# A change to a kernel

A Trainium2 kernel in raw Bass. Each change is traced through the code before it is run; then its result is given, and at the end why.

## The inputs

From the reference program:

~~~python
D_MODEL = 1024
BATCH = 1
SEQ = 512
DEPTH = 1
HEAD_DIM = 64
A_HEADS = 6
A_BRANCHES = ((128, 1), (512, 4), (2048, 16))
B_HEADS = 4
B_KEY_DIM = 32
B_VAL_DIM = 64
B_GATE_RANK = 16
B_GATE_TAU = 16.0
B_CHUNK = 16
C_HEADS = 6
C_BLOCK = 256
C_TOPK = 3
C_QCHUNK = 16
REL_BUCKETS = 32
REL_MAX_DIST = 2048
D_FF = 4 * D_MODEL
EPS = 1e-6
NEG_INF = -1e30
A_WIDTH = A_HEADS * HEAD_DIM
B_QK = B_HEADS * B_KEY_DIM
B_WIDTH = B_HEADS * B_VAL_DIM
C_WIDTH = C_HEADS * HEAD_DIM
MIX_WIDTH = A_WIDTH + B_WIDTH + C_WIDTH
IN_SIZES = (A_WIDTH, A_WIDTH, A_WIDTH, B_QK, B_QK, B_WIDTH, B_WIDTH, B_GATE_RANK, C_WIDTH, C_WIDTH, C_WIDTH)
IN_WIDTH = sum(IN_SIZES)
D_RNN = 1280
RNN_BLOCK = 64
N_RNN_BLOCKS = D_RNN // RNN_BLOCK
CONV_WIDTH = 4
LRU_C = 8.0
N_HEADS_MLA = 16
QK_NOPE = 64
QK_ROPE = 32
V_HEAD = 64
Q_LORA = 384
KV_LORA = 256
ROPE_THETA = 10000.0
Q_BLOCK = 128
D_FF_2 = 2816
FFN_CONV = 3
D_IN = D_RNN + Q_LORA + KV_LORA + QK_ROPE + 2 * D_MODEL
def setup_inputs(seed=0):
    out = dict(first_inputs(seed))
    for name, value in second_inputs(seed + 1).items():
        if name != "x":
            out[name + "_2"] = value
    return out
def setup_inputs(seed=0):
    import zlib
    import numpy as np
    out = dict(_drawn_inputs(seed))
    spreads = {}
    factors = {'norm1_w': 3.622,
     'gla_b_a': 4.137,
     'gla_norm_w': 8.0,
     'norm2_w': 3.366,
     'final_norm_w': 2.829,
     'b_ada_2': 3.409,
     'norm1_g_2': 8.0,
     'conv_b_2': 7.486,
     'b_gate_a_2': 64.0,
     'b_gate_x_2': 64.0,
     'q_norm_g_2': 8.0,
     'w_uq_2': 3.319,
     'kv_norm_g_2': 8.0,
     'norm2_g_2': 8.0,
     'ffn_conv_b_2': 33.593,
     'final_g_2': 7.708}
    for name, (base, spread) in spreads.items():
        noise = np.random.default_rng([zlib.crc32(name.encode()), seed]).standard_normal(out[name].shape)
        drawn = base * np.exp(spread * noise) if base else spread * noise
        out[name] = __import__('jax').numpy.asarray(drawn.astype(out[name].dtype))
    for name, factor in factors.items():
        out[name] = (out[name] * factor).astype(out[name].dtype)
    return out
~~~

## The kernel

This version passes the check below. Parts that the changes do not touch are left out, as marked.

~~~python
import math
from contextlib import ExitStack
import numpy as np
import concourse.bass as bass
from concourse import mybir
F32 = mybir.dt.float32
F32R = mybir.dt.float32r
I32 = mybir.dt.int32
ACT = mybir.ActivationFunctionType
ALU = mybir.AluOpType
AX_X = mybir.AxisListType.X
ds = bass.ds
P = 128
SEQ = 512
D_MODEL = 1024
KT = D_MODEL // P
TB = SEQ // P
# ... lines 18 to 20 left out
HEAD_DIM = 64
# ... lines 22 to 25 left out
A_W, C_W, B_QK, B_W = A_HEADS * HEAD_DIM, C_HEADS * HEAD_DIM, B_HEADS * B_KEY, B_HEADS * B_VAL
# ... lines 27 to 31 left out
PAIRS = (A_HEADS + C_HEADS) // 2
# ... lines 33 to 69 left out
C_IDENT, C_STRIP = 0, P
# ... lines 71 to 76 left out
def shape_constants():
# ... lines 78 to 89 left out
    scale = math.sqrt(HEAD_DIM)
# ... lines 91 to 117 left out
        self.eng, self.sem, self.before, self.k, self.at, self.inside = eng, sem, 0, 0, 0, False
# ... lines 119 to 124 left out
        self.before, self.k, self.at, self.inside = self.before + self.per * rounds, 0, 0, False
# ... lines 126 to 141 left out
def hybrid_stack(nc, io, out):
    Phase.slots = Phase.blocks = 0
    ctx = ExitStack()
    with ctx:
        sems = {}
        def S(name):
            if name not in sems:
                sems[name] = ctx.enter_context(nc.semaphore(name))
            return sems[name]
# ... lines 151 to 161 left out
        actH = keep("actH", [P, KT, SEQ], F32R)
        actL_at = top[0]
        actL = keep("actL", [P, KT, SEQ], F32R)
# ... lines 165 to 176 left out
        astat = keep("astat", [P, 3, 2, TB, 2])
# ... lines 178 to 182 left out
        ident = const[:, C_IDENT:C_IDENT + P]
# ... lines 184 to 195 left out
        bT, qT, kT, Vt, oTok, oSq, Z, vb, kvp, scanned, qs = region([
            ("bT", [P, NB_B, SEQ], F32), ("qT", [P, PAIRS, SEQ], F32), ("kT", [P, PAIRS, SEQ], F32),
            ("Vt", [P, PAIRS, TB, P], F32), ("oTok", [P, TB, B_W], F32),
            ("oSq", [P, TB, B_W], F32), ("Z", [P, 2, 2, SEQ], F32),
            ("vb", [P, 2, GLA_GROUP, SEQ], F32), ("kvp", [P, GLA_GROUP, SEQ], F32), ("scanned", [P, 2, SEQ], F32),
            ("qs", [P, 2, GLA_GROUP, SEQ], F32)])
        vb0 = R + sum(size(t.shape) for t in (bT, qT, kT, Vt, oTok, oSq, Z))
        (LP,) = region([("LP", [P, 2, 2, TB * (TB + 1) // 2 * P], F32)], vb0)
        (PT,) = region([("PT", [P, 2, TB, SEQ], F32)], vb0 + size(vb.shape) + size(kvp.shape) + size(scanned.shape))
# ... lines 205 to 224 left out
            ("LP2", [P, 2, 2, TB * (TB + 1) // 2 * P], F32), ("CSe", [P, SEQ], F32), ("CSo", [P, SEQ], F32),
            ("Vf", [P, SEQ], F32)], rest)
        CS = (CSe, CSo)
        (lat,) = region([("lat", [P, QT + KVT, SEQ], F32)], rest + size(LP2.shape) // 2)
        posb, rotk, rott = region([("posb", [P, SEQ], I32), ("rotk", [P, SEQ], F32), ("rott", [P, SEQ], F32)], rest)
        cg, cv, act2 = region([("cg", [P, 2, SEQ], F32), ("cv", [P, 2, SEQ], F32), ("act2", [P, 2, SEQ], F32)], rest)
        yout, yrow = region([("yout", [P, 2, SEQ], F32), ("yrow", [P, TB, D_MODEL], F32)], rest)
        ps = ctx.enter_context(nc.psum_tensor("ps", [P, 8, SEQ], F32))
        gla_decay, gla_query = ps[:, 4, :], ps[:, 7, :]
        tab_dram = nc.dram_tensor("tab_dram", [2 * PAIRS, TAB], F32, kind="Internal").ap()
        strip_dram = nc.dram_tensor("strip_dram", [2 * PAIRS, P, SEQ], F32, kind="Internal").ap()
        bv_dram = nc.dram_tensor("bv_dram", [B_W, SEQ], F32, kind="Internal").ap()
        gB = Phase(NB_B)
        gQK = Phase(4 * PAIRS // 2)
        gV = Phase(PAIRS)
        gOut = Phase(KT)
        gFF = [(Phase(KT, counted=False), Phase(KT, counted=False)) for _ in range(FF_GROUPS)]
        gX = Phase(RT)
        gGate = Phase(2 * KT, counted=False)
        gLat = Phase(QT + KVT)
        gRope = Phase(1)
        gPR = Phase(KT, RNN_KS)
        gVal = Phase(KVT, counted=False)
        gHead = Phase(N_MLA // 2, counted=False)
        gPM = Phase(KT)
        gOut2 = Phase(KT)
        gUp = Phase(2 * FT, counted=False)
        gDown = Phase(KT, DOWN_KS)
        M_PAIRS = N_MLA // 2
        def m_score_bank(p, i, e):
            return 2 + (2 * TB * p + 2 * i + e) % 3
        def a_score_bank(i, e):
            return 2 * e + i % 2
        def a_bank(p, i, e):
            return 4 + (2 * TB * p + 2 * i + e) % 3
        s_raw = [S("raw0_loaded"), S("raw1_loaded")]
# ... lines 261 to 266 stand in the diff
        slot_base = {}
        total = [0, 0]
        for ph, dmas in ([(gB, 1), (gQK, 1), (gV, 1), (gOut, 3)] + [(g, 1) for pair in gFF for g in pair]
                         + [(gX, 1), (gGate, 1), (gLat, 1), (gRope, 3), (gPR, 1), (gVal, 1), (gHead, 9), (gPM, 1), (gOut2, 1),
                            (gUp, 1), (gDown, 1)]):
            loads[ph] = dmas
            slot_base[ph] = list(total)
            for n in range(ph.nb * len(ph.ks)):
                total[ph.slot(n)] += 16 * dmas
        def landed(ph, j, i=0, per=2):
            slot = ph.slot(j)
            k = len([x for x in range(j + 1) if ph.slot(x) == slot])
            return s_raw[slot], i * (16 * loads[ph] * (per // 2)) + (slot_base[ph][slot] + 16 * loads[ph] * k)
        norms = [("n1", KT, 1, 1), ("n2", KT, 1, 2), ("n3", KT, 0, 2), ("n4", KT, 1, 2), ("nq", QT, 1, 0),
                 ("nkv", KVT, 1, 0), ("n5", KT, 1, 2), ("n6", KT, 0, 2)]
        def N(name, kind, v):
            if kind in ("mean", "power", "spread"):
                name = {"n3": "n4", "n4": "n3"}.get(name, name)
            apart = kind in ("squared", "added")
            if name == "n4" and apart:
                return S("n4_" + kind), v
            for other, tiles, split, running in norms:
                if other == name:
                    return S("norm_" + kind), v
                if other != "n4" or not apart:
                    v += {"root": running == 0, "mean": running > 0, "power": running > 0, "spread": running > 0, "squared": tiles,
                          "added": (tiles - running) * (running > 0), "started": running == 2,
                          "summed": 1 if running else tiles, "done": tiles * (1 - split)}.get(kind, tiles * split)
        FF_SLOTS = 2 * KT
        block = ctx.enter_context(nc.Block())
        @block.sync
        def _(sp):
            def load(n, slot, pieces):
                if not isinstance(n, int) or n >= 2:
                    sp.wait_ge(s_lo, n - 1)
                for dst, src in pieces:
# ... lines 303 to 313 left out
            for h in range(2):
                q = slice(h * D_MODEL // 2, (h + 1) * D_MODEL // 2)
# ... lines 316 to 353 left out
            def gla_values(g, par):
                if not isinstance(g, int) or g >= 2:
                    sp.wait_ge(S("gla_scanned"), GLA_GROUP * g - GLA_GROUP)
                for h in range(B_HEADS):
                    src = bv_dram[ds(h * B_VAL + GLA_GROUP * g, GLA_GROUP), :].rearrange("v t -> (v t)")
                    sp.dma_start(vb[h * B_KEY:(h + 1) * B_KEY, par, :, :].rearrange("p v t -> p (v t)"),
                                 src.unsqueeze(0).to_broadcast([B_KEY, GLA_GROUP * SEQ])
# ... lines 361 to 430 left out
            def rnn_gates(t, par):
                if not isinstance(t, int) or t >= 2:
                    sp.wait_ge(S("rnn_gated"), t - 1)
                for w, bd in ((wga, BDa), (wgx, BDx)):
                    for b in range(2):
                        q = slice(b * RNN_BLOCK, (b + 1) * RNN_BLOCK)
# ... lines 437 to 440 left out
            sp.dma_start(posr[:], io["positions_2"].to_broadcast([P, SEQ])).then_inc(S("reset_loaded"), 16)
# ... lines 442 to 456 left out
            sp.dma_start(posb[:], io["positions_2"].to_broadcast([P, SEQ])).then_inc(S("pos_loaded"), 16)
# ... lines 458 to 497 left out
            y_rows = out[0].rearrange("(t p) d -> p t d", p=P)
            for t in range(TB):
                sp.wait_ge(S(f"rows_scaled{t % 2}"), t // 2 + 1)
                sp.dma_start(y_rows[:, t, :], yrow[:, t, :]).then_inc(S("stored"), 16)
            sp.wait_ge(S("stored"), 16 * TB)
        @block.gpsimd
        def _(pool):
            def low(n, slot, kts=KT):
                pool.wait_ge(s_hi, n + 1)
                nc.gpsimd.tensor_tensor(WL[slot][:, 0:kts, :], Wraw[slot][:, 0:kts, :],
                                        WH[slot][:, 0:kts, :].bitcast(F32), ALU.subtract).then_inc(s_lo, 1)
            def lows(ph, per, rounds, first=0, extra=0):
                def body(i):
                    for j in range(per):
                        low((per + extra) * i + (ph.n0 + first + j), ph.slot(first + j), ph.ks[(first + j) % len(ph.ks)])
                repeat(pool, rounds, body)
            def power(name, at=0):
                pool.wait_ge(*N(name, "mean", 1))
                nc.gpsimd.tensor_tensor(rtok[:, at + 1, :], rtok[:, at, :], half[:], ALU.pow).then_inc(S("norm_power"), 1)
            nc.gpsimd.memset(half[:], -0.5).then_inc(S("half_set"), 1)
            nc.gpsimd.memset(ones[:], 1.0).then_inc(S("ones_set"), 1)
            lows(gB, 2, 1)
            pool.wait_ge(S("half_set"), 1)
            power("n1")
            lows(gB, 2, NB_B // 2 - 1, first=2)
            lows(gB, 1, 1, first=NB_B - 1)
            def gla_products(g, par):
                pool.wait_ge(S(f"gla_values{par}"), 32 * g + (64 - 32 * par))
                for j in range(GLA_GROUP - par):
                    if not isinstance(g, int) or g > 0:
                        pool.wait_ge(S("gla_scanned"), GLA_GROUP * g + (j + 1 - GLA_GROUP))
                    nc.gpsimd.tensor_tensor(kvp[:, j, :], bT[:, 1, :], vb[:, par, j, :], ALU.mult).then_inc(S("gla_kv"), 1)
            lows(gQK, 2, 1)
            def gla_round(i):
                for j in range(2):
                    gla_products(2 * i + j, j)
# ... lines 534 to 547 stand in the diff
            def ff_group(o):
                for gi in range(2):
                    for half in range(2):
                        ph = gFF[gi][half]
                        def body(p, ph=ph):
                            for j in range(2):
                                low(2 * FF_SLOTS * o + 2 * p + (ph.n0 + j), ph.slot(j))
                        if gi or half or o:
                            repeat(pool, KT // 2, body)
                        else:
                            low(ph.n0, ph.slot(0))
                            power("n2")
                            low(ph.n0 + 1, ph.slot(1))
                            repeat(pool, KT // 2 - 1, lambda p: body(p + 1))
            for o in range(FF_GROUPS // 2):
                ff_group(o)
            lows(gX, 1, 1)
            power("n4", 2)
            power("n3")
            lows(gX, 1, 1, first=1)
            pool.wait_ge(S("ada_used"), 1 + 2 * KT * FF_GROUPS)
            nc.gpsimd.memset(BDa[:], 0.0).then_inc(S("bd_cleared"), 1)
            nc.gpsimd.memset(BDx[:], 0.0).then_inc(S("bd_cleared"), 1)
            lows(gX, 2, RT // 2 - 1, first=2)
            lows(gGate, 2, KT)
            lows(gLat, 2, (QT + KVT) // 2)
            lows(gLat, 1, 1, first=QT + KVT - 1)
            lows(gRope, 1, 1)
            lows(gPR, 4, KT // 2)
            lows(gVal, KVT, 1)
            lows(gHead, 2, 1)
            def m_normalize(p, i):
                n, off = (i + 1) * P, i * (i + 1) // 2 * P
                pool.wait_ge(S("m_recip"), TB * p + i + 1)
                nc.gpsimd.tensor_scalar(LP2[:, p % 2, 0, off:off + n], LP2[:, p % 2, 0, off:off + n],
                                        astat[:, 2, p % 2, i, 0:1], None, ALU.mult).then_inc(S("m_normed0"), 1)
# ... lines 584 to 596 left out
        def _(act):
# ... lines 598 to 647 left out
            norm_highs("n1", KT, lambda k: actH[:, k, :])
# ... lines 649 to 663 left out
                  ps[:, gQK.bank(j), :], ACT.Copy).then_inc(s_ev, 1)
            def qk_round(i):
                for j in range(4):
                    high(gQK, 2 + j, 4 * i + (gQK.n0 + 2 + j), landed(gQK, 2 + j, i, 4))
                    qk_evac(i, j)
            repeat(act, PAIRS // 2 - 1, qk_round)
            last = PAIRS // 2 - 1
            for j in range(4):
                if j < 2:
                    high(gQK, 2 + j, 4 * last + gQK.n0 + 2 + j, landed(gQK, 2 + j, last, 4))
                else:
                    high(gV, j - 2, gV.n0 + j - 2, landed(gV, j - 2))
                qk_evac(last, j)
            def values_turned(v):
                act.wait_ge(S("v_turned"), v + 1)
                A(Vt[:, v // 2 + PAIRS // 2 * (v % 2), :, :].rearrange("p t d -> p (t d)"), ps[:, 5 + v % 2, :], ACT.Copy
                  ).then_inc(S("values_turned"), 1)
            def sums_out(b):
                act.wait_ge(S("gla_summed"), (b + 1) * GLA_GROUP * SUM_GROUPS)
                A(T[b][:], ps[:, 2 + b, :], ACT.Copy).then_inc(S("gla_out_of_psum"), 1)
            sums_out(0)
            for v in range(PAIRS):
                if v + 2 < PAIRS:
                    high(gV, v + 2, gV.n0 + v + 2, landed(gV, v + 2))
                act.wait_ge(s_mm, gV.n0 + v + 1)
                if v >= 2:
                    act.wait_ge(S("v_turned"), v - 1)
                A(T[2 + v % 2][:], ps[:, gV.bank(v), :], ACT.Copy).then_inc(s_ev, 1)
                if v:
                    values_turned(v - 1)
            values_turned(PAIRS - 1)
            sums_out(1)
            act.wait_ge(S("gla_ms"), 1)
            A(T[0][:, 0:16], T[0][:, 0:16], ACT.Sqrt, bias=epsc, scale=1.0 / B_VAL).then_inc(S("gla_root"), 1)
            highs(gOut, 2, 1)
            for e in range(2):
# ... lines 700 to 706 stand in the diff
                n, off = (i + 1) * P, i * (i + 1) // 2 * P
                act.wait_ge(S("a_logits"), 2 * TB * p + 2 * i + e + 1)
                A(LP[:, p % 2, e, off:off + n], LP[:, p % 2, e, off:off + n], ACT.Exp,
                  bias=astat[:, 0, p % 2, i, e:e + 1], scale=-1.0, accum_out=astat[:, 1, p % 2, i, e:e + 1]
                  ).then_inc(S("a_exp"), 1)
            def a_turned(p, i):
                act.wait_ge(S("a_turned"), 2 * TB * p + 2 * i + 1)
                A(PT[:, 0, 0:i + 1, i * P:(i + 1) * P],
                  ps[:, a_bank(p, i, 0), 0:(i + 1) * P].rearrange("p (k q) -> p k q", q=P), ACT.Copy
                  ).then_inc(S("a_pt0"), 1)
            def a_step(p):
                for i in range(TB):
# ... lines 719 to 728 stand in the diff
                a_step(p)
            pair_high("a", PAIRS - 1, actH)
            def out_squares(name, ph, next_high):
                def body(i, last=False):
                    for j in range(2):
                        if last and j == 0:
                            next_high(0)
                        elif not last:
                            high(ph, 2 + j, 2 * i + (ph.n0 + 2 + j), landed(ph, 2 + j, i))
                        square(name, 2 * i + j, j, (s_ev, 2 * i + (ph.b0 + j + 1)))
                    if last:
                        next_high(1)
                peeled(act, KT // 2 - 1, body)
                body(KT // 2 - 1, True)
            out_squares("n2", gOut, lambda j: ff_high(gFF[0][0], j, 0, 0))
            norm_highs("n2", KT, lambda k: actH[:, k, :])
            A(cact[:], vec[:, VEC["c_2"]:VEC["c_2"] + KT], ACT.Silu).then_inc(S("c_ready"), 1)
            own.done(A(nsp[:, 1, :], vec[:, VEC["lru_param_2"]:VEC["lru_param_2"] + RT], ACT.Abs))
            A(nsp[:, 1, :], nsp[:, 1, :], ACT.Exp, scale=-1.0).then_inc(S("lru_exp"), 1)
            def relu(ph, o, gi, p, j):
                b = 2 * FF_SLOTS * o + 2 * p + (ph.b0 + j)
                f = 2 * KT * o + 2 * p + (KT * gi + j)
                act.wait_ge(s_mm, 2 * FF_SLOTS * o + 2 * p + (ph.n0 + j + 1))
                if not isinstance(f, int) or f >= 2:
                    act.wait_ge(S("hid_squared"), f - 1)
                A(T[j][:], ps[:, ph.bank(j), :], ACT.Relu).then_inc(s_ev_act, 1)
            def square_high(o, gi, p, j):
                f = 2 * KT * o + 2 * p + (KT * gi + j)
                act.wait_ge(S("hid_squared"), f + 1)
                A(UH[:, ds(2 * p + (KT * gi + j), 1), :].rearrange("p a t -> p (a t)"), T[2 + j][:], ACT.Copy
                  ).then_inc(S("hid_high"), 1)
            s_ev_act = S("hid_relu")
            def ff_group(o):
                for gi in range(2):
                    one, two = gFF[gi]
# ... lines 764 to 799 left out
            norm_highs("n4", KT, lambda k: actH[:, k, :], lambda k: mod[:, k:k + 1])
# ... lines 801 to 869 left out
            norm_highs("nq", QT, lambda k: actH[:, k, :])
            pr_high(2)
            pr_high(3)
            norm_highs("nkv", KVT, lambda k: actH[:, QT + k, :])
# ... lines 874 to 883 left out
            def keys_evac(p):
                for e in range(2):
                    q = slice(NOPE * e, NOPE * (e + 1))
                    act.wait_ge(S("m_k_made"), p + 1)
                    A(Kp[q, e, :], ps[q, 1, :], ACT.Copy).then_inc(S("m_k_ready"), 1)
            def m_exp(p, i, e):
                n, off = (i + 1) * P, i * (i + 1) // 2 * P
                act.wait_ge(S("m_logits"), 2 * TB * p + 2 * i + e + 1)
                A(LP2[:, p % 2, e, off:off + n], LP2[:, p % 2, e, off:off + n], ACT.Exp,
                  bias=astat[:, 0, p % 2, i, e:e + 1], scale=-1.0, accum_out=astat[:, 1, p % 2, i, e:e + 1]
# ... lines 894 to 899 left out
            for p in range(M_PAIRS):
                if p >= 2:
                    pair_high("m", p - 2, UH)
# ... lines 903 to 913 left out
            pair_high("m", M_PAIRS - 2, UH)
            for i in range(TB):
                m_turned(M_PAIRS - 1, i)
            pair_high("m", M_PAIRS - 1, UH)
            def merged_high(p, j):
                act.wait_ge(S("merged"), 2 * p + (j + 1))
                A(actH[:, ds(2 * p + j, 1), :].rearrange("p a t -> p (a t)"), T[j][:], ACT.Copy).then_inc(S("merged_high"), 1)
# ... lines 921 to 932 left out
            norm_highs("n5", KT, lambda k: actH[:, k, :], lambda k: mod[:, 3 * KT + k:3 * KT + k + 1])
# ... lines 934 to 978 left out
        def _(dve):
# ... lines 980 to 1063 left out
            for h in range(2):
                q = slice(h * TAB // 2, (h + 1) * TAB // 2)
                V.scalar_tensor_tensor(tabs[:, q], ps[0:2 * PAIRS, 3 + h, 0:TAB // 2], math.sqrt(HEAD_DIM), maskt[:, q],
                                       ALU.mult, ALU.add).then_inc(S("tabs_ready"), 1)
            norm_parts("n1", KT, lambda k: xT[:, k, :], lambda k: vcol("norm1_w", k), lambda k: actL[:, k, :],
                       lambda k: actH[:, k, :])
# ... lines 1070 to 1109 left out
                    gla_read(g, par, GLA_GROUP - 1)
            peeled(dve, GLA_GROUPS // 2, gla_round)
            for b in range(2):
                dve.wait_ge(S("gla_tokens"), b + 1)
                for t in range(TB):
                    own.done(V.tensor_copy(
                        oTok[:, t, :].rearrange("p (h b u j) -> p b h u j", b=2, u=SUM_GROUPS, j=GLA_GROUP)[:, b],
                        ps[:, 2 + b, t * P:(t + 1) * P].rearrange("p (j u h) -> p h u j", j=GLA_GROUP, u=SUM_GROUPS)))
            own.done(V.tensor_tensor(oSq[:], oTok[:], oTok[:], ALU.mult))
            V.tensor_reduce(T[0][:, 0:TB * B_HEADS], oSq[:].rearrange("p t (h v) -> p (t h) v", v=B_VAL), AX_X, ALU.add
                            ).then_inc(S("gla_ms"), 1)
            dve.wait_ge(S("gla_root"), 1)
            own.done(V.reciprocal(T[0][:, 0:TB * B_HEADS], T[0][:, 0:TB * B_HEADS]))
            V.tensor_tensor(oTok[:].rearrange("p t (h v) -> p (t h) v", v=B_VAL),
                            oTok[:].rearrange("p t (h v) -> p (t h) v", v=B_VAL),
                            T[0][:, 0:TB * B_HEADS].unsqueeze(2).to_broadcast([P, TB * B_HEADS, B_VAL]), ALU.mult
                            ).then_inc(S("gla_normed"), 1)
            for e in range(2):
                dve.wait_ge(S("gla_turned"), e + 1)
                dve.wait_ge(S("gla_silu"), 1)
                dve.wait_ge(S("v_turned"), PAIRS)
                V.scalar_tensor_tensor(T[2 + e][:], ps[:, 5 + e, :], vcol("gla_norm_w", e), bT[:, 4 + e, :], ALU.mult, ALU.mult
                                       ).then_inc(S("gla_out"), 1)
            for e in range(2):
                dve.wait_ge(S("gla_high"), e + 1)
                k = 2 * A_W // P + e
                V.tensor_tensor(actL[:, k, :], T[2 + e][:], actH[:, k, :].bitcast(F32), ALU.subtract
                                ).then_inc(S("gla_low"), 1)
            def pair_low(pre, p, dstL, dstH):
                dve.wait_ge(S(pre + "_high"), p + 1)
                q = lambda t: t[:, ds(p, 1), :].rearrange("p a t -> p (a t)")
                V.tensor_tensor(q(dstL), ps[:, 7, :], q(dstH).bitcast(F32), ALU.subtract).then_inc(S(pre + "_low"), 1)
            SC_A = HEAD_DIM ** -0.5
            def a_logits(p, i, e):
                n, off = (i + 1) * P, i * (i + 1) // 2 * P
                dve.wait_ge(S("a_scored"), 2 * TB * p + 2 * i + e + 1)
# ... lines 1146 to 1158 stand in the diff
                              ps[:, a_bank(p, i, 1), 0:(i + 1) * P].rearrange("p (k q) -> p k q", q=P)
                              ).then_inc(S("a_pt1"), 1)
            def a_step(p):
                if p < PAIRS:
                    dve.wait_ge(S(f"strip_loaded{p % 2}"), 32 * (p // 2 + 1))
                for i in range(TB):
# ... lines 1165 to 1183 stand in the diff
            dve.wait_ge(s_ev, gOut.b0 + KT)
            mean("n2")
            norm_parts("n2", KT, lambda k: xT[:, k, :], lambda k: vcol("norm2_w", k), lambda k: actL[:, k, :],
                       lambda k: actH[:, k, :])
            dve.wait_ge(S("c_ready"), 1)
            sp0, sp1, sp2 = nsp[:, 0, :], nsp[:, 1, :], nsp[:, 2, :]
            dve.wait_ge(S("lru_exp"), 1)
            own.done(V.tensor_scalar(sp0, sp1, 2.0, None, ALU.add))
            own.done(V.reciprocal(sp0, sp0))
            own.done(V.tensor_tensor(sp1, sp1, sp0, ALU.mult))
            own.done(V.tensor_tensor(sp2, sp1, sp1, ALU.mult))
            own.done(V.tensor_scalar(sp0, sp2, 1.0 / LOG_TERMS[0], 1.0 / LOG_TERMS[1], ALU.mult, ALU.add))
            for term in LOG_TERMS[2:]:
                own.done(V.tensor_tensor(sp0, sp0, sp2, ALU.mult))
                own.done(V.tensor_scalar(sp0, sp0, 1.0 / term, None, ALU.add))
            own.done(V.scalar_tensor_tensor(sp1, sp1, 2.0, sp0, ALU.mult, ALU.mult))
            own.done(V.tensor_scalar(sp0, vec[:, VEC["lru_param_2"]:VEC["lru_param_2"] + RT], -1.0, 0.0,
                                     ALU.mult, ALU.max))
            own.done(V.tensor_tensor(sp0, sp0, sp1, ALU.add))
            own.done(V.tensor_scalar(sp0, sp0, -LRU_C, None, ALU.mult))
            def ada_chunk(o, gi, half, p, j, h):
                c = 4 * KT * o + 2 * p + (2 * KT * gi + KT * half + j)
                e = 2 * h + j
                nth = KT * o + (KT // 2 * gi + KT // 4 * half)
                q = (p - h) // 2 if isinstance(p, int) else None
                v = 16 * nth + (16 * q if q is not None else (p - h) * 8) + 16
                dve.wait_ge(S(f"ada_loaded{e}"), v)
                dve.wait_ge(S("ada_used"), c + 1)
                q = adaacc[:, ds(ADA_COLS * (4 * o + 2 * gi + half), ADA_COLS)]
                V.scalar_tensor_tensor(q, wada[:, e, :], cact[:, ds(2 * p + j, 1)], q, ALU.mult, ALU.add
                                       ).then_inc(S("ada_used"), 1)
            def by_two(body):
                return lambda q: (body(2 * q, 0), body(2 * q + 1, 1))
            def ff_group(o):
                for gi in range(2):
                    one, two = gFF[gi]
# ... lines 1220 to 1276 left out
            norm_split("n4", KT, lambda k: xT[:, k, :], lambda k: gainA[:, 0, k:k + 1], lambda k: actL[:, k, :],
                       lambda k: actH[:, k, :], shift=lambda k: mod[:, k:k + 1], bank=4)
# ... lines 1279 to 1367 left out
            own.done(V.reciprocal(rstd[:], rstd[:]))
# ... lines 1369 to 1371 left out
            own.done(V.reciprocal(Vf[:], Vf[:]))
            for k in range(QT):
                low("nq", k, lambda k: actL[:, k, :], lambda k: actH[:, k, :], None)
# ... lines 1375 to 1385 left out
            for k in range(KVT):
                low("nkv", k, lambda k: actL[:, QT + k, :], lambda k: actH[:, QT + k, :], None)
# ... lines 1388 to 1395 left out
            def m_maximum(p, i, e):
                n, off = (i + 1) * P, i * (i + 1) // 2 * P
                dve.wait_ge(S("m_scored"), 2 * TB * p + 2 * i + e + 1)
                V.tensor_tensor_reduce(LP2[:, p % 2, e, off:off + n], ps[:, m_score_bank(p, i, e), 0:n],
                                       strip[:, (TB - 1 - i) * P:SEQ], -(QKD ** -0.5), BIG, ALU.add, ALU.min,
                                       astat[:, 0, p % 2, i, e:e + 1]).then_inc(S("m_logits"), 1)
            def m_recips(p, i):
                n, off = (i + 1) * P, i * (i + 1) // 2 * P
                dve.wait_ge(S("m_exp"), 2 * TB * p + 2 * i + 2)
                V.reciprocal(astat[:, 2, p % 2, i, :], astat[:, 1, p % 2, i, :]).then_inc(S("m_recip"), 1)
                dve.wait_ge(S("m_recip"), TB * p + i + 1)
                V.tensor_scalar(LP2[:, p % 2, 1, off:off + n], LP2[:, p % 2, 1, off:off + n], astat[:, 2, p % 2, i, 1:2], None,
# ... lines 1408 to 1414 left out
            for p in range(M_PAIRS):
                for i in range(TB):
# ... lines 1417 to 1422 left out
                    if i == 1 and p >= 2:
                        pair_low("m", p - 2, UL, UH)
# ... lines 1425 to 1428 left out
            pair_low("m", M_PAIRS - 2, UL, UH)
            for i in range(TB):
                m_turned(M_PAIRS - 1, i)
            pair_low("m", M_PAIRS - 1, UL, UH)
            def pm_round(i):
# ... lines 1434 to 1441 left out
                for j in range(2):
                    m = lambda t: t[:, ds(2 * i + j, 1), :].rearrange("p a t -> p (a t)")
                    dve.wait_ge(S("merged_high"), 2 * i + (j + 1))
                    V.tensor_tensor(m(actL), T[j][:], m(actH).bitcast(F32), ALU.subtract).then_inc(S("merged_low"), 1)
# ... lines 1446 to 1450 left out
            norm_parts("n5", KT, lambda k: xT[:, k, :], lambda k: gainA[:, 1, k:k + 1], lambda k: actL[:, k, :],
                       lambda k: actH[:, k, :], shift=lambda k: mod[:, 3 * KT + k:3 * KT + k + 1])
# ... lines 1453 to 1498 left out
        def _(pe):
            MM = nc.tensor.matmul
            def three(o, wh, wl, ah, al, first, last):
                MM(o, wh, ah, start=first, stop=False)
                MM(o, wh, al, start=False, stop=False)
                return MM(o, wl, ah, start=False, stop=last)
# ... lines 1505 to 1532 left out
            x_in = lambda part, k: (actH, actL)[part][:, k, :]
            def mean_square(name, tiles, bank=2):
                for k in range(tiles):
                    pe.wait_ge(*N(name, "squared", k + 1))
                    MM(ps[:, bank, :], ones[:], T[k % 2][:], start=(k == 0), stop=(k == tiles - 1)
                       ).then_inc(S("norm_summed"), 1)
            def norm_columns(k, bank):
                for t in range(TB):
                    mm = MM(ps[:, bank, t:t + 1], T[k][:, t * P:(t + 1) * P], ones[:, 0:1], start=True, stop=True)
# ... lines 1542 to 1548 left out
            def spread(name, ready, bank=2, at=1):
                pe.wait_ge(*ready)
                for t in range(TB):
                    mm = MM(ps[:, bank, t * P:(t + 1) * P], rtok[:, at, t:t + 1].to_broadcast([P, P]), ident,
                            start=True, stop=True)
                mm.then_inc(S("norm_spread"), 1)
            def keep_clock(n, bank=7):
                for _ in range(n):
                    MM(ps[:, bank, 0:P], ident, ones[:], start=True, stop=True)
# ... lines 1558 to 1581 left out
            for k in range(KT):
# ... lines 1583 to 1585 left out
                for t in range(TB):
                    mm = nc.tensor.transpose(ps[:, 6 + k % 2, t * P:(t + 1) * P], xn[:, t, k * P:(k + 1) * P], ident)
                mm.then_inc(S("x_transposed"), 1)
            pe.wait_ge(S("vec_loaded"), 16 * sum(len(g) for g in VEC_GROUPS))
            for g, (at, n) in enumerate(VEC_ROWS):
                nc.tensor.transpose(ps[:, 2 + g, 0:n], vrows[0:n, g, :], ident[0:n, 0:n]).then_inc(S("vec_transposed"), 1)
# ... lines 1592 to 1596 left out
            for h in range(2):
                mm = MM(ps[0:2 * PAIRS, 3 + h, 0:TAB // 2], relb[:], onehot[:, h * TAB // 2:(h + 1) * TAB // 2],
# ... lines 1599 to 1606 left out
            MM(ps[:, 2, :], wa2[:], bT[0:B_RANK, NB_B - 1, :], start=True, stop=True).then_inc(S("gla_z"), 1)
            def gla_sums(g, par):
                bank, u = 2 + g // SUM_GROUPS, g % SUM_GROUPS
                def after(k):
# ... lines 1611 to 1613 left out
                    for j in range(GLA_GROUP):
                        mm = MM(ps[SUM_ROWS * j:SUM_ROWS * (j + 1), bank, :], headsum(u), qs[:, par, j, :],
# ... lines 1616 to 1618 left out
            def turn_sums(b):
                pe.wait_ge(S("gla_out_of_psum"), b + 1)
                for t in range(TB):
                    mm = nc.tensor.transpose(ps[:, 2 + b, t * P:(t + 1) * P], T[b][:, t * P:(t + 1) * P], ident)
                mm.then_inc(S("gla_tokens"), 1)
            products(gQK, 2, 1, x_in)
            def qk_round(i):
                for j in range(2):
                    block_product(gQK, 2 * i + (gQK.n0 + 2 + j), j, 0, x_in, 0, None, free(2 * i + (gQK.b0 + 2 + j)),
                                  gla_sums(2 * i + j, j))
            for i in range(PAIRS - 1):
                qk_round(i)
            def turn_values(v):
                pe.wait_ge(s_ev, gV.b0 + v + 1)
                if v >= 2:
                    pe.wait_ge(S("values_turned"), v - 1)
                for t in range(TB):
                    q = slice(t * P, (t + 1) * P)
                    mm = nc.tensor.transpose(ps[:, 5 + v % 2, q], T[2 + v % 2][:, q], ident)
                mm.then_inc(S("v_turned"), 1)
            for v in range(PAIRS):
                block_product(gV, gV.n0 + v, v, 0, x_in, 0, None, free(gV.b0 + v), gla_sums(2 * PAIRS - 2 + v, v % 2))
                if v:
                    turn_values(v - 1)
                if v == 1:
                    turn_sums(0)
            turn_values(PAIRS - 1)
            turn_sums(1)
            pe.wait_ge(S("gla_normed"), 1)
            for e in range(2):
                for t in range(TB):
                    mm = nc.tensor.transpose(ps[:, 5 + e, t * P:(t + 1) * P], oTok[:, t, e * P:(e + 1) * P], ident)
                mm.then_inc(S("gla_turned"), 1)
            def a_scores(p, i):
                n = (i + 1) * P
                if p > 0 or i >= 2:
                    pe.wait_ge(S("a_logits"), 2 * TB * p + 2 * i - 2)
                for e in range(2):
                    q = slice(HEAD_DIM * e, HEAD_DIM * (e + 1))
                    MM(ps[:, a_score_bank(i, e), 0:n], qT[q, p, i * P:(i + 1) * P], kT[q, p, 0:n], start=True, stop=True
                       ).then_inc(S("a_scored"), 1)
# ... lines 1660 to 1666 stand in the diff
                        pe.wait_ge(S("a_pt0"), TB * p + i)
                    for k in range(i + 1):
                        mm = nc.tensor.transpose(ps[:, a_bank(p, i, e), k * P:(k + 1) * P],
                                                 LP[:, p % 2, e, off + k * P:off + (k + 1) * P], ident)
                    mm.then_inc(S("a_turned"), 1)
            def a_weigh(p):
                pe.wait_ge(S("a_pt0"), TB * (p + 1))
# ... lines 1674 to 1690 stand in the diff
                    a_turn(p - 1, TB - 1)
            pe.wait_ge(S("values_turned"), PAIRS)
# ... lines 1693 to 1698 stand in the diff
            norm_factors("n2")
            n2 = lambda k: N("n2", "low", k + 1)
            def ada_sums(f):
                pe.wait_ge(S("ada_used"), 1 + KT * (f + 1))
                for m in range(f * ADA_COLS // P, (f + 1) * ADA_COLS // P):
                    mm = MM(ps[:, 3 if f < ADA_LATE else 7, m:m + 1], adaacc[:, m * P:(m + 1) * P], ones[:, 0:1], start=True, stop=True)
                mm.then_inc(S("ada_summed"), 1)
            def ff_group(o):
                for gi in range(2):
                    one, two = gFF[gi]
                    hid = lambda part, k, gi=gi: (UH, UL)[part][:, KT * gi + k, :]
                    blocks = KT * (2 * o + gi)
                    n = 2 * FF_SLOTS * o
                    def first(p, one=one, blocks=blocks, n=n):
                        for j in range(2):
                            block_product(one, 2 * p + (n + one.n0 + j), j, 0, x_in, 0, None,
                                          [(S("hid_relu"), 2 * p + (blocks + j - 1))])
                    pair_product(one, n + one.n0, x_in, n2, lambda j: [(S("x_added"), blocks - 1 + j) if blocks
                                                                       else (s_ev, gOut.b0 + KT - 1 + j)],
                                 lag=KT if blocks else LAG)
                    if blocks and blocks // KT * 2 - 1 < ADA_LATE:
                        ada_sums(blocks // KT * 2 - 1)
                    repeat(pe, KT // 2 - 1, lambda p: first(p + 1))
                    def second(p, two=two, hid=hid, blocks=blocks, n=n):
                        for j in range(2):
                            block_product(two, 2 * p + (n + two.n0 + j), j, 0, hid, 0, None,
                                          [(S("x_added"), 2 * p + (blocks + j - 1))])
                    pair_product(two, n + two.n0, hid, lambda k: (S("hid_low"), blocks + k + 1),
                                 lambda j: [(S("hid_relu"), blocks + KT - 1 + j)])
                    if blocks // KT * 2 < ADA_LATE:
                        ada_sums(blocks // KT * 2)
                    repeat(pe, KT // 2 - 1, lambda p: second(p + 1))
            ff_group(0)
            ff_group(1)
            sum_first("n3")
            sum_first("n4", 4, 4)
# ... lines 1735 to 1744 left out
            def rnn_gate(t, j):
# ... lines 1746 to 1750 left out
                MM(ps[:, 2 + 2 * j, :], BDa[:, j, :], x, start=True, stop=True)
                MM(ps[:, 3 + 2 * j, :], BDx[:, j, :], x, start=True, stop=True).then_inc(S("rnn_gated"), 1)
# ... lines 1753 to 1775 left out
            for k in range(KVT):
                slot = gVal.slot(k)
                pe.wait_ge(s_lo, gVal.n0 + k + 1)
                for b in ((*range(2, 2 * TB), 0, 1), range(2 * TB))[k]:
                    if k == 0 and b == 0:
                        pe.wait_ge(s_ev, gPR.b0 + KT)
                    t = slice(b // 2 * P, (b // 2 + 1) * P)
                    wh, wl = (w[slot][:, b % 2 * TB:(b % 2 + 1) * TB, :].rearrange("p k c -> p (k c)") for w in (WH, WL))
                    MM(ps[:, b, :], actH[:, QT + k, t], wh, start=(k == 0), stop=False)
                    MM(ps[:, b, :], actH[:, QT + k, t], wl, start=False, stop=False)
                    mm = MM(ps[:, b, :], actL[:, QT + k, t], wh, start=False, stop=(k == KVT - 1))
# ... lines 1787 to 1789 left out
            def pair_products(p):
# ... lines 1791 to 1799 left out
                for k in range(QT):
                    mm = three(ps[:, 0, :], wh[:, k, :], wl[:, k, :], actH[:, k, :], actL[:, k, :], k == 0, k == QT - 1)
# ... lines 1802 to 1804 left out
                for k in range(KVT):
                    mm = three(ps[:, 1, :], wh[:, 2 * QT + k, :], wl[:, 2 * QT + k, :], actH[:, QT + k, :], actL[:, QT + k, :],
# ... lines 1807 to 1809 left out
                for k in range(QT):
                    mm = three(ps[:, 0, :], wh[:, QT + k, :], wl[:, QT + k, :], actH[:, k, :], actL[:, k, :],
                               k == 0, k == QT - 1)
                mm.then_inc(s_mm, 1)
            def m_scores(p, i):
                n = (i + 1) * P
                for e in range(2):
# ... lines 1817 to 1819 left out
                    MM(ps[:, m_score_bank(p, i, e), 0:n], Qp[:, e, i * P:(i + 1) * P], Kp[:, e, 0:n], start=True, stop=True
                       ).then_inc(S("m_scored"), 1)
            def m_turn(p, i):
                off = i * (i + 1) // 2 * P
                for e in range(2):
# ... lines 1825 to 1827 left out
                    for k in range(i + 1):
                        mm = nc.tensor.transpose(ps[:, 5 + e, k * P:(k + 1) * P],
                                                 LP2[:, p % 2, e, off + k * P:off + (k + 1) * P], ident)
                    mm.then_inc(S("m_turned"), 1)
            def m_weigh(p):
# ... lines 1833 to 1836 left out
                for k in range(TB):
                    for e in range(2):
                        at = VH * (2 * p + e)
                        mm = MM(ps[VH * e:VH * (e + 1), 7, k * P:SEQ], Vtok[k][:, at:at + VH], PT2[e][:, k, k * P:SEQ],
                                start=(k == 0), stop=(k == TB - 1))
                mm.then_inc(S("m_weighted"), 1)
# ... lines 1843 to 1884 left out
            def turn_rows(k, par):
# ... lines 1886 to 1888 left out
                for t in range(TB):
                    mm = nc.tensor.transpose(ps[:, 4 + par, t * P:(t + 1) * P], yout[:, par, t * P:(t + 1) * P], ident)
# ... lines 1891 to 1929 left out
~~~

## The check

Each version is built for the chip and then run in the instruction-level simulator with its race detector on. The run must end, and the outputs must be finite and agree with the reference within bounds. A version can fail by a data race, a semaphore race, a deadlock, NaN or inf, wrong values, a read of memory that it has not written, or a refusal by the build. The simulator fills memory that was never written with NaN and refuses most reads of bytes that still belong to an earlier tile. The race detector takes semaphore waits and drains, with what follows from them, as order. Queue order serves between TensorE's matmuls and transposes, except in the row-tile case below; on another engine it does not order a compute instruction's write after an earlier compute instruction's read, whatever the distance. It also counts as data races, when nothing orders them, two engines on one PSUM bank and 32-partition quadrant, reads included; two matmuls from different row tiles of one tiling mode into one bank and quadrant; and two Pool instructions in which different Q7 cores both read or both write the same 16 partitions, the cores being counted from each operand's start partition. A wait on an engine's compute instruction covers its earlier compute instructions. Most reads of SBUF or PSUM bytes last written under another tensor's name are refused, padding included.

## Change 1, to the kernel above

~~~diff
--- before.py
+++ after.py
@@ -261,6 +261,7 @@
         s_hi, s_lo = S("weights_high"), S("weights_low")
         s_mm = S("block_multiplied")
         s_ev = S("block_evacuated")
+        a_tokens = oSq[:, 0:2, :].rearrange("p t c -> p (t c)")
         def wcols(name, rows0, kts):
             return io[name][rows0:rows0 + kts * P, :].rearrange("(k p) c -> p k c", p=P)
         loads = {}
@@ -534,14 +535,6 @@
                     low(2 * i + (gQK.n0 + 2 + j), gQK.slot(j))
             peeled(pool, GLA_GROUPS // 2, gla_round)
             lows(gOut, 2, 1)
-            def a_normalize(p, i):
-                n, off = (i + 1) * P, i * (i + 1) // 2 * P
-                pool.wait_ge(S("a_recip"), TB * p + i + 1)
-                nc.gpsimd.tensor_scalar(LP[:, p % 2, 0, off:off + n], LP[:, p % 2, 0, off:off + n],
-                                        astat[:, 2, p % 2, i, 0:1], None, ALU.mult).then_inc(S("a_normed0"), 1)
-            for p in range(PAIRS):
-                for i in range(TB):
-                    a_normalize(p, i)
             pool.wait_ge(S("a_low"), PAIRS)
             nc.gpsimd.memset(adaacc[:], 0.0).then_inc(S("ada_used"), 1)
             lows(gOut, 2, KT // 2 - 1, first=2)
@@ -700,7 +693,7 @@
                 act.wait_ge(S("gla_out"), e + 1)
                 A(actH[:, 2 * A_W // P + e, :], T[2 + e][:], ACT.Copy).then_inc(S("gla_high"), 1)
             def pair_high(pre, p, dst):
-                act.wait_ge(S(pre + "_weighted"), p + 1)
+                act.wait_ge(S(pre + "_turned_back"), p + 1)
                 A(dst[:, ds(p, 1), :].rearrange("p a t -> p (a t)"), ps[:, 7, :], ACT.Copy
                   ).then_inc(S(pre + "_high"), 1)
             def a_exp(p, i, e):
@@ -719,10 +712,10 @@
                     if p < PAIRS:
                         a_exp(p, i, 0)
                         a_exp(p, i, 1)
-                    if p >= 2 and i == 1:
-                        pair_high("a", p - 2, actH)
                     if 1 <= i and 1 <= p:
                         a_turned(p - 1, i - 1)
+                if p >= 2:
+                    pair_high("a", p - 2, actH)
                 if p >= 1:
                     a_turned(p - 1, TB - 1)
             for p in range(PAIRS + 1):
@@ -1146,13 +1139,16 @@
                 V.tensor_tensor_reduce(LP[:, p % 2, e, off:off + n], ps[:, a_score_bank(i, e), 0:n],
                                        Z[:, p % 2, e, (TB - 1 - i) * P:SEQ], -SC_A, BIG, ALU.add, ALU.min,
                                        astat[:, 0, p % 2, i, e:e + 1]).then_inc(S("a_logits"), 1)
-            def a_recips(p, i):
-                dve.wait_ge(S("a_exp"), 2 * TB * p + 2 * i + 2)
-                V.reciprocal(astat[:, 2, p % 2, i, :], astat[:, 1, p % 2, i, :]).then_inc(S("a_recip"), 1)
-                dve.wait_ge(S("a_recip"), TB * p + i + 1)
-                n, off = (i + 1) * P, i * (i + 1) // 2 * P
-                V.tensor_scalar(LP[:, p % 2, 1, off:off + n], LP[:, p % 2, 1, off:off + n], astat[:, 2, p % 2, i, 1:2], None,
-                                ALU.mult).then_inc(S("a_normed1"), 1)
+            def a_recips(p):
+                dve.wait_ge(S("a_exp"), 2 * TB * (p + 1))
+                V.reciprocal(astat[:, 2, p % 2, :, :], astat[:, 1, p % 2, :, :]).then_inc(S("a_recip"), 1)
+            def a_scaled(p):
+                dve.wait_ge(S("a_recip"), p + 1)
+                dve.wait_ge(S("a_weighted"), p + 1)
+                by_head = lambda t: t.rearrange("p (g d) -> p g d", d=HEAD_DIM)
+                V.tensor_tensor(by_head(a_tokens), by_head(ps[:, 7, :]),
+                                astat[:, 2, p % 2, :, :].rearrange("p i e -> p (i e)").unsqueeze(2)
+                                .to_broadcast([P, 2 * TB, HEAD_DIM]), ALU.mult).then_inc(S("a_scaled"), 1)
             def a_turned(p, i):
                 dve.wait_ge(S("a_turned"), 2 * TB * p + 2 * i + 2)
                 V.tensor_copy(PT[:, 1, 0:i + 1, i * P:(i + 1) * P],
@@ -1165,19 +1161,19 @@
                     if p < PAIRS:
                         a_logits(p, i, 0)
                         a_logits(p, i, 1)
+                    if p >= 1 and i == 0:
+                        a_recips(p - 1)
                     if p >= 2 and i == 2:
-                        pair_low("a", p - 2, actL, actH)
-                    if 1 <= i:
-                        if p < PAIRS:
-                            a_recips(p, i - 1)
-                        if p >= 1:
-                            a_turned(p - 1, i - 1)
-                if p < PAIRS:
-                    a_recips(p, TB - 1)
+                        a_scaled(p - 2)
+                    if p >= 1 and i >= 1:
+                        a_turned(p - 1, i - 1)
                 if p >= 1:
                     a_turned(p - 1, TB - 1)
+                if p >= 2:
+                    pair_low("a", p - 2, actL, actH)
             for p in range(PAIRS + 1):
                 a_step(p)
+            a_scaled(PAIRS - 1)
             pair_low("a", PAIRS - 1, actL, actH)
             peeled(dve, KT // 2 - 1, adds(gOut, "n2"))
             adds(gOut, "n2")(KT // 2 - 1)
@@ -1660,7 +1656,7 @@
             def a_turn(p, i):
                 off = i * (i + 1) // 2 * P
                 for e in range(2):
-                    pe.wait_ge(S(f"a_normed{e}"), TB * p + i + 1)
+                    pe.wait_ge(S("a_exp"), 2 * TB * p + 2 * i + e + 1)
                     if e == 0 and TB * p + i >= 2:
                         pe.wait_ge(S("a_pt1"), TB * p + i - 1)
                     if e == 1 and TB * p + i >= 1:
@@ -1674,17 +1670,25 @@
                 pe.wait_ge(S("a_pt1"), TB * (p + 1))
                 if p > 0:
                     pe.wait_ge(S("a_low"), p)
-                for k in range(TB):
+                for i in range(TB):
                     for e in range(2):
-                        q = slice(HEAD_DIM * e, HEAD_DIM * (e + 1))
-                        mm = MM(ps[q, 7, k * P:SEQ], Vt[:, p, k, q], PT[:, e, k, k * P:SEQ], start=(k == 0), stop=(k == TB - 1))
+                        for k in range(i + 1):
+                            mm = MM(ps[:, 7, i * P + e * HEAD_DIM:i * P + (e + 1) * HEAD_DIM], PT[:, e, k, i * P:(i + 1) * P],
+                                    Vt[:, p, k, e * HEAD_DIM:(e + 1) * HEAD_DIM], start=(k == 0), stop=(k == i))
                 mm.then_inc(S("a_weighted"), 1)
+            def a_back(p):
+                pe.wait_ge(S("a_scaled"), p + 1)
+                for t in range(TB):
+                    mm = nc.tensor.transpose(ps[:, 7, t * P:(t + 1) * P], a_tokens[:, t * P:(t + 1) * P], ident)
+                mm.then_inc(S("a_turned_back"), 1)
             def a_step(p):
                 for i in range(TB):
                     if p < PAIRS:
                         a_scores(p, i)
                     if i == 1 and p >= 2:
                         a_weigh(p - 2)
+                    if i == 3 and p >= 2:
+                        a_back(p - 2)
                     if i >= 1 and p >= 1:
                         a_turn(p - 1, i - 1)
                 if p >= 1:
@@ -1693,6 +1697,7 @@
             for p in range(PAIRS + 1):
                 a_step(p)
             a_weigh(PAIRS - 1)
+            a_back(PAIRS - 1)
             pair_product(gOut, gOut.n0, x_in, lambda k: (S("a_low"), k + 1) if k < PAIRS else (S("gla_low"), k + 1 - PAIRS),
                          lambda j: free(gOut.b0 + j), [*range(PAIRS, KT), *range(PAIRS)])
             products(gOut, 2, KT // 2 - 1, x_in, first=2)
~~~

### Trace

**1. The hunks, in order.**
- Names: `a_tokens` views `oSq[:, 0:2, :]` as [128, 512].
- Pool: `a_normalize` goes, with its waits on `a_recip` and its increments of `a_normed0`.
- ACT helper: `pair_high(pre, p, dst)` now waits on `pre + "_turned_back"` instead of `pre + "_weighted"`.
- ACT step: `pair_high("a", p - 2, actH)` moves from i == 1 to after the i loop.
- DVE: `a_recips(p)` takes the whole pair. New `a_scaled` reads bank 7 and `astat[:, 2]` and writes `a_tokens`. `a_normed1` goes.
- DVE step: recips at i == 0, scaled at i == 2, `pair_low` last, plus a final `a_scaled(PAIRS - 1)`.
- PE: `a_turn` waits on `a_exp`. `a_weigh` puts queries on partitions. New `a_back` transposes `a_tokens` into bank 7 and increments `a_turned_back`. It is called at i == 3 and once after the loop.

**2. Shapes and legality.** `oSq` is [128, 4, 256], so the view is 512 wide. `PAIRS` is (6+6)/2 = 6. In `a_weigh` the stationary operand is `PT[:, e, k, i*P:(i+1)*P]`, keys by 128 queries, and the moving operand is `Vt[:, p, k, ...]`, keys by 64. The output is [128, 64] at column 128i + 64e, inside one bank. `a_scaled` is a VectorE op with one PSUM tensor input, one SBUF input and an SBUF output. The Trainium skill (PSUM) allows at most one PSUM tensor input, so this is legal. `astat[:, 2, p % 2]` is [128, 4, 2], giving 8 factors for 8 groups of 64.

**3. Does the algebra hold?** Group g = 2i + e in bank 7 is query block i, head e. `"p i e -> p (i e)"` gives the same index. Transposing block t turns columns 64e + d into partitions 64e + d and queries into columns 128t onward, which is the old layout. Row scaling commutes with the product. Each group starts and ends before the next, so a `start` that clears the bank's written-bits leaves the finished columns' data alone. Values agree.

**4. Do the removed normalisations leave `LP` unordered?** `a_turn(p, i)` waits for `a_exp` at 8p + 2i + e + 1, exactly the in-place Exp it reads. For (0, 0, 0) that is 1, for (3, 2, 1) it is 30, and for (5, 3, 1) it is 48, the full count of 6·8. Slot reuse: `a_logits(2, 0, 0)` overwrites `LP[:, 0]`. DVE earlier ran `a_turned(0, 3)` at the end of step 1, which waits for `a_turned` >= 8, all transposes of pair 0. That closes the write after read.

**5. Is `astat` safe?** Exp of pair 2 rewrites `astat[:, 1, 0]`, read by `a_recips(0)` in DVE step 1. ACT waits for `a_logits` >= 17, a later DVE instruction that covers the reciprocal. `a_logits(2)` rewrites `astat[:, 0, 0]`; `a_recips(0)` already waited for `a_exp` >= 8. The factor slot `astat[:, 2, 0]` is read by `a_scaled(0)` in step 2 and rewritten by `a_recips(2)` in step 3. Queue order alone would not order that pair on DVE. `pair_low("a", 0, ...)` at the end of step 2 waits for `a_high` >= 1, which ACT posts after `a_turned_back` >= 1, which PE posts after `a_scaled` >= 1. The chain orders them.

**6. `a_tokens` and bank 7.** The old `oSq` contents are read by the reduce that posts `gla_ms`; ACT's root waits on it and DVE waits on `gla_root`, so the first new write is ordered. Rewriting in `a_scaled(p + 1)` follows `pair_low(p)`, whose chain covers the PE reads in `a_back(p)`. In bank 7, `a_weigh(p)` waits for `a_low` >= p, `a_scaled` waits for `a_weighted` >= p + 1, and `a_back` waits for `a_scaled` >= p + 1. Then ACT and DVE read in turn. No overlap remains.

**7. `PT`.** `a_weigh(0)` in PE step 2 precedes `a_turn(1, 0)` in program order. ACT's rewrite for pair 1 waits for `a_turned` >= 9 and DVE's for >= 10, both posted after those matmuls, so the reads are finished.

**8. Does the attention A pipeline stall?** Take step 2. PE at i = 1 runs `a_weigh(0)`, needing `a_pt0` and `a_pt1` >= 4, both posted at the end of step 1. DVE at i = 2 runs `a_scaled(0)`, needing `a_weighted` >= 1, and its earlier `a_turned(1, 0)` needs a PE transpose from i = 1. PE at i = 3 issues scores and then `a_back(0)`, needing `a_scaled` >= 1; DVE reaches it without any PE work from i = 3. ACT then evacuates (1, 2) and reaches `pair_high` with `a_turned_back` = 1. Step 6 has no scores and keeps that order. The tail gives `a_weighted` 6, `a_scaled` 6, `a_turned_back` 6, `a_low` 6, so Pool's `pool.wait_ge(S("a_low"), PAIRS)` is met.

**9. Who else calls the altered helper?** ACT also runs `pair_high("m", p - 2, UH)` from p = 2, then `pair_high("m", M_PAIRS - 2, UH)` and `pair_high("m", M_PAIRS - 1, UH)`. `pre` is `"m"`, so the wait is now `S("m_turned_back")` >= 1 for pair 0. `m_weigh` ends with `mm.then_inc(S("m_weighted"), 1)`. The only new producer is `mm.then_inc(S("a_turned_back"), 1)`, inside `a_back`. `S(name)` creates a fresh semaphore for an unseen name, so building the wait raises no missing name. Could an omitted line post it? The diff adds none, and the old code had no use for the name: its `pair_high` waited on `m_weighted`. No second definition of `pair_high` is printed, and nothing in the diff adds one.

**10. Following it.** With M_PAIRS = 8, ACT reaches p = 2 and waits for `m_turned_back` >= 1, which stays 0. `m_high` is posted inside that same helper, so DVE stops at the latest in `pair_low("m", 0, UL, UH)` on `m_high` >= 1. Later `m_exp` instructions on ACT never issue, and the run cannot end.

**11. Weighing.** The A half holds: its riskiest reuse, `astat[:, 2]` and `a_tokens`, is closed by the `a_high` wait in `pair_low`. The shared helper strands the second attention on every schedule. The forecast is a hang at the first `pair_high("m", 0, UH)`, with no earlier race or build refusal found.

Verdict before the run: it deadlocks (chance of passing: 3 in 100).

### Result

The version deadlocked.

~~~text
DeadlockException: Deadlock detected!
simulate(): machine quiescent with 44 timeline(s) still parked — deadlock:
  core 0 I-10495: parked on SemWait { wait: SyncWait { sync_type: semaphore, id: 199, ant_name: Some("m_pt0"), wait_mode: sem_ge_imm, wait_value: Some(5), wait_reg: None }, receive_overhead_ns: 29 }
  core 0 I-1537: parked on SemWait { wait: SyncWait { sync_type: semaphore, id: 103, ant_name: Some("weights_low"), wait_mode: sem_ge_imm, wait_value: Some(152), wait_reg: None }, receive_overhead_ns: 0 }
  core 0 I-2095: parked on SemWait { wait: SyncWait { sync_type: semaphore, id: 102, ant_name: Some("weights_high"), wait_mode: sem_ge_imm, wait_value: Some(152), wait_reg: None }, receive_overhead_ns: 35 }
[cut]
~~~

## Trying a fix

Steps 9 and 10 found it: `pair_high` waits on `m_turned_back`, which nothing posts. PE's park on `m_pt0` >= 5 is 4 + 1, likely pair 1's first turn behind the stopped ACT; the `weights_low` and `weights_high` parks at 152 look downstream. The message is cut. The wait's name must depend on `pre`.

~~~diff
--- before.py
+++ after.py
@@ -694,5 +694,5 @@
                 A(actH[:, 2 * A_W // P + e, :], T[2 + e][:], ACT.Copy).then_inc(S("gla_high"), 1)
             def pair_high(pre, p, dst):
-                act.wait_ge(S(pre + "_turned_back"), p + 1)
+                act.wait_ge(S({"a": "a_turned_back", "m": "m_weighted"}[pre]), p + 1)
                 A(dst[:, ds(p, 1), :].rearrange("p a t -> p (a t)"), ps[:, 7, :], ACT.Copy
                   ).then_inc(S(pre + "_high"), 1)
~~~

The second attention again waits on `m_weighted`, posted by `m_weigh`, while the first keeps `a_turned_back`, posted by `a_back`. Counts stay p + 1 for both. The remaining risk is what the deadlock hid: code after the first attention has not run with this change, and a race on `astat` or `oSq` reuse, or on bank 7 between attentions, could show. The first attention itself ran past its end, which weighs for a pass. Chance of passing: 80 in 100.

The patched version passed the check.

The run confirms that giving the `"m"` calls `m_weighted` again ends the hang; the patched version was not run on a chip. The printed part of the message names no wait on `m_turned_back`; the pass with only that line changed ties the hang to it. The patch cures the fault and gives up nothing of the change. Two readings need correcting:

- "code after the first attention has not run with this change" is false, since a wait on `m_pt0` >= 5 lies inside the second attention.
- "likely pair 1's first turn" guesses at left-out lines; by `a_turn`'s pattern, 5 is TB + 1, the turn at i = 1.

No other place needs mending.

## Why change 1 failed

The rule comes from the code: a `wait_ge` for a count above 0 needs increments that reach it, and `S(name)` makes a semaphore for any name asked of it. Before the change one suffix served both prefixes, because both attentions post their `_weighted` semaphore after filling `ps[:, 7, :]`. A chip would be harmed too: the Trainium skill's page on debugging hangs lists unsatisfiable semaphore waits as a cause (not run).

The trace in hindsight. The trace's forecast was right. Step 9 decided it, by taking the other callers of the altered helper and finding only `a_turned_back` posted. Recounted: `a_exp` values 1, 30 and 48, `a_turned` >= 8, 9 and 10, and `a_logits` >= 17 all hold.

Step 10's M_PAIRS = 8 rests on left-out `N_MLA`, and its stopping place for DVE on left-out loop lines; the excerpt does not show DVE there. Step 9 also had to assume that no left-out line posts `m_turned_back`; the deadlock and the passing run settle that. The patched version keeps the whole A rewrite, which supports steps 2 to 8 for the simulator.

To carry over. When a change alters the wait in a helper whose semaphore name is built from a prefix, expand the name for every caller and find increments that reach the count each one waits for, above all where semaphores are created on first use.
